# A change to a kernel

A Trainium2 kernel in raw Bass. Each change is traced through the code before it is run; then its result is given, and at the end why.

## The inputs

From the reference program:

~~~python
D_MODEL = 1024
BATCH = 1
SEQ = 256
DEPTH = 2
GRID_W = 64
CTX_LEN = 256
N_MIXERS = 3
N_MOD = 9
D_FF = 2816
MACARON_W = 0.5
NORM_EPS = 1e-6
NEG_INF = -1e9
DA_HEADS = 8
DA_HEAD_DIM = 64
DA_Q_BLOCK = 128
ROPE_BASE = 10000.0
ROPE_PAIRS = DA_HEAD_DIM // 4
NA_HEADS = 16
NA_HEAD_DIM = D_MODEL // NA_HEADS
NA_ROWS = 8
NA_COLS = 16
RW_HEAD = 64
RW_HEADS = D_MODEL // RW_HEAD
RW_DECAY_LORA = 64
RW_AAA_LORA = 64
RW_GATE_LORA = 160
RW_LN_EPS = 64e-5
RMS_EPS = 1e-6
Q_BLOCK = 128
MLA_HEADS = 4
MLA_NOPE = 64
MLA_ROPE = 32
MLA_V = 64
MLA_Q_LORA = 256
MLA_KV_LORA = 128
MLA_WIDTH = MLA_HEADS * MLA_V
ROPE_THETA = 10000.0
GDN_HEADS = 4
GDN_DK = 128
GDN_DV = 128
GDN_CONV = 4
GDN_CHUNK = 64
GDN_WIDTH = GDN_HEADS * GDN_DV
MOBA_HEADS = 4
MOBA_DH = 64
MOBA_BLOCK = 256
MOBA_TOPK = 3
MOBA_WIDTH = MOBA_HEADS * MOBA_DH
T5_BUCKETS = 32
T5_MAX_DIST = 2048
MIX_WIDTH = MLA_WIDTH + GDN_WIDTH + MOBA_WIDTH
IN_COLS = sum(IN_SIZES)
_drawn_inputs = setup_inputs
def setup_inputs(seed=0):
    out = dict(first_inputs(seed))
    for name, value in second_inputs(seed + 1).items():
        if name != "x":
            out[name + "_2"] = value
    return out
def setup_inputs(seed=0):
    import zlib
    import numpy as np
    out = dict(_drawn_inputs(seed))
    spreads = {}
    factors = {'da_subln_g': 3.15,
     'na_rpb': 5.884,
     'norm_w_2': 6.126,
     'mla_q_norm_2': 8.0,
     'mla_kv_norm_2': 8.0,
     'gdn_norm_w_2': 8.0,
     't5_table_2': 3.663,
     'final_norm_w_2': 2.808}
    for name, (base, spread) in spreads.items():
        noise = np.random.default_rng([zlib.crc32(name.encode()), seed]).standard_normal(out[name].shape)
        drawn = base * np.exp(spread * noise) if base else spread * noise
        out[name] = __import__('jax').numpy.asarray(drawn.astype(out[name].dtype))
    for name, factor in factors.items():
        out[name] = (out[name] * factor).astype(out[name].dtype)
    return out
~~~

## The kernel

This version passes the check below. Parts that the changes do not touch are left out, as marked.

~~~python
from contextlib import ExitStack, contextmanager
import numpy as np
import concourse.bass as bass
from concourse import mybir
F32 = mybir.dt.float32
F32R = mybir.dt.float32r
ALU = mybir.AluOpType
ACT = mybir.ActivationFunctionType
AX = mybir.AxisListType
P = 128
D = 1024
DC = D // P
CTX, SEQ = 256, 256
T = CTX + SEQ
TT = T // P
LAYERS = 2
N_MOD = 9
F = 2816
FC = F // P
F0 = 12
SLOT = DC * 256
EPS = 1e-6
ADA_N = 512
ADA_HEAD = 5
GRID_W = 64
ROWS = SEQ // GRID_W
NA_ROWS, NA_COLS = 8, 16
NA_H = 16
RPB_R, RPB_C = 2 * NA_ROWS - 1, 2 * NA_COLS - 1
SPAN = (ROWS - 1) * RPB_C + GRID_W
LAM_INIT = 0.2
NEG = -1e30
IN2 = 3752
MLA_H, NOPE, ROPE, MLA_QK = 4, 64, 32, 96
GH = 4
GN = GH * (SEQ // P)
LEVELS = 7
CONV = 4
TAB = 384
PAD = CONV - 1
CONST_COLS = {}
# ... lines 42 to 104 left out
CONSTS = _constants()
class Tally:
    def __init__(self):
        self.n, self.term = 0, None
    def up(self, k=1):
        self.n += k
        return self.now()
    def now(self):
        return self.n if self.term is None else self.term + self.n
class Banks(Tally):
    def __init__(self, first, count):
        super().__init__()
        self.first, self.count, self.turn = first, count, None
    def take(self):
        bank = self.first + self.n % self.count
        free = self.n // self.count
        if self.turn is not None:
            free = self.turn + free
        return bank, self.up(), free
# ... lines 124 to 126 left out
        before = [t.n for t, _ in tallies]
# ... lines 128 to 139 left out
def build(nc, A, out, const, tab_dram, rows_dram):
    with ExitStack() as ctx:
        def sb(name, shape):
            return ctx.enter_context(nc.sbuf_tensor(name, shape, F32))
        def sem(name):
            return ctx.enter_context(nc.semaphore(name))
        banks = ctx.enter_context(nc.psum_tensor("banks", [P, 8, 512], F32))
        psum = [banks[:, b, :] for b in range(8)]
        hT = sb("hT", [P, DC, T])
        with nc.sbuf_tensor("scratch", [P, 2 * DC * T], F32) as scratch:
            pass
        uR = ctx.enter_context(nc.sbuf_tensor("uR", [P, 2, DC, T], F32R))
        with nc.sbuf_tensor("gR", [P, 2, F0, T], F32R) as gR:
# ... lines 153 to 156 left out
        wh = ctx.enter_context(nc.sbuf_tensor("wh", [P, 2, SLOT], F32R))
        wl = ctx.enter_context(nc.sbuf_tensor("wl", [P, 2, SLOT], F32R))
        cst = sb("cst", [P, CONSTS.shape[1]])
        vec = sb("vec", [P, 4, P])
        mod = sb("mod", [P, LAYERS, N_MOD * DC, 2])
        coefA = sb("coefA", [P, 6, DC, 2])
        coefG = sb("coefG", [P, 6, DC, 2])
        lams = sb("lams", [P, 8])
        warm = sb("warm", [P, 1])
        stat = sb("stat", [P, 2, 32])
        diag = sb("diag", [P, T])
        half = sb("half", [P, 2, T])
        with nc.sbuf_tensor("ada_buf", [P, 768 + DC * ADA_N], F32) as ada_buf:
# ... lines 170 to 195 left out
        HH = NA_H // 2
# ... lines 197 to 199 left out
        def c(name):
            a, b = CONST_COLS[name]
            return cst[:, a:b]
# ... lines 203 to 211 left out
        def piece(store, n):
            at[0] += n
            return store[:, at[0] - n:at[0]]
        def three(ap, m):
            return ap.rearrange("p (m n) -> p m n", m=m)
# ... lines 217 to 237 left out
        XT = three(piece(big, GN * P), GN)
        Ym = three(piece(big, GN * P), GN)
        LT = three(piece(big, GN * P), GN)
# ... lines 241 to 245 left out
        EG = three(piece(yflat, GH * P), GH)
# ... lines 247 to 256 left out
        def v_norm(l, g):
            return vec[:, 0, (l * 6 + g) * DC:(l * 6 + g + 1) * DC]
        V_C, V_CC, V_NW = 96, 104, 112
        V_FIN, V_SUB, V_Q, V_KV, V_GN = 72, 80, 81, 85, 87
# ... lines 261 to 296 left out
        var_ready = sem("var_ready")
        root_ready = sem("root_ready")
# ... lines 299 to 325 left out
        block = ctx.enter_context(nc.Block())
        def da_items():
            for h in range(8):
                for t in range(TT):
                    nk = CTX if t < CTX // P else T
                    yield dict(
                        q=[bigc[64 * j:64 * j + 64, h, t * P:t * P + P] for j in range(2)],
                        k=[bigc[64 * j:64 * j + 64, 8 + h, 0:nk] for j in range(2)], nk=nk, scale=0.125,
                        v=[vtok[:, kt, h * P:h * P + P] for kt in range(nk // P)], rows=(0, P), cols=t * P)
        def na_items():
            for h in range(NA_H):
                r = 64 * (h % 2)
                for t in range(SEQ // P):
                    yield dict(
                        q=[bigc[r:r + 64, h // 2, CTX + t * P:CTX + t * P + P]], k=[bigc[r:r + 64, 8 + h // 2, :]],
                        nk=T, scale=1.0, na=(h, t),
                        v=[vtok[:, kt, h * 64:h * 64 + 64] for kt in range(TT)], rows=(r, r + 64), cols=t * P)
        def mla_items():
            for h in range(MLA_H):
                r = 64 * (h % 2)
                for t in range(2):
                    nk = (t + 1) * P
                    yield dict(q=[mq[0:MLA_QK, h, t * P:t * P + P]], k=[mk[0:MLA_QK, h, 0:nk]], nk=nk, scale=1.0,
                               bias=brev[:, 4, P * (1 - t):P * (1 - t) + nk],
                               v=[mv[:, kt, h * 64:h * 64 + 64] for kt in range(t + 1)], rows=(r, r + 64), cols=t * P)
        def moba_items():
            for h in range(4):
                r = 64 * (h % 2)
                for t in range(2):
                    nk = (t + 1) * P
                    yield dict(q=[mbq[r:r + 64, h // 2, t * P:t * P + P]], k=[mbk[r:r + 64, h // 2, 0:nk]], nk=nk,
                               scale=1.0, bias=brev[:, h, P * (1 - t):P * (1 - t) + nk],
                               v=[mbv[:, kt, h * 64:h * 64 + 64] for kt in range(t + 1)], rows=(r, r + 64),
                               cols=t * P)
        def item_base(counter, n):
            counter[0] += n
            return counter[0] - n
        HY = [(0, 256), (256, 160), (416, 256)] + [(672 + 256 * b, 256) for b in range(8)] + \
             [(2720, 8), (2728, 256), (2984, 256), (3240, 256), (3496, 256)]
        STAGES = ["ada", "ffn00", "da", "ffn01", "ffn10", "na", "ffn11", "hy0", "hy1"]
        run = STAGES
        ADA_STAGES = ("ffn00", "ffn01", "ffn10")
        ADA_TAIL = [24, 27, 30, 33]
        ADA_TAIL_FIRST = 16
        DA_STEPS = range(-8, 37)
        def da_unit(n):
            g, i = divmod(n + 8, 8)
            return (g, i) if g < 4 else (4, None)
        def da_head(n, after):
            h, r = divmod(n - 3 - after, 4)
            return h if r == 0 and 0 <= h < 8 else None
        def da_products():
            plan, taken, full = {}, 0, 0
            def take(key, counted=1):
                nonlocal taken, full
                full += counted
                plan[key] = (taken % 2, taken // 2, full)
                taken += 1
# ... lines 384 to 396 left out
        GA = da_products()
        def ada_parts(st):
            return (False, True) if st == "ffn10" else (st in ADA_STAGES,) * 2
        SIZES = []
        for st in run:
# ... lines 402 to 408 left out
        U_BEFORE_NA = 5 * 2 * DC
        U_BEFORE_HY1 = U_BEFORE_NA + 2 * DC + 4
        @block.sync
        def _(sp):
# ... lines 413 to 437 left out
            def small_tables():
                sp.wait_ge(line_ready, 1)
                sp.dma_start(tab_dram, tline).then_inc(line_out, 16)
                sp.wait_ge(line_out, 16)
            nblk = Tally()
            def block_in(s, pairs):
                b = nblk.now()
                if not isinstance(b, int) or b >= 2:
                    sp.wait_ge(w_lo, b - 1)
                nblk.up()
                for dst, src in pairs:
                    sp.dma_start(dst, src).then_inc(w_in[s], 16)
# ... lines 450 to 471 left out
            def cut(view, b, width, c0=0):
                if isinstance(b, int):
                    return view[:, :, c0 + b * width:c0 + (b + 1) * width]
                return view[:, :, bass.ds(b * width + c0, width)]
            def slot_of(s, kc, width):
                return wraw[:, s, 0:kc * width].rearrange("p (k n) -> p k n", k=kc)
            def columns(view, kc, width, c0=0):
                m = kc // 2
                return lambda s, b: [(slot_of(s, kc, width)[:, 0:m], cut(view, b, width, c0)[:, 0:m]),
                                     (slot_of(s, kc, width)[:, m:kc], cut(view, b, width, c0)[:, m:kc])]
# ... lines 482 to 487 left out
                        def gates(s, b, k0=k0):
                            slot = wraw[:, s, :].rearrange("p (k a n) -> p k a n", k=DC, a=2)
                            return [(slot[:, :, a], cut(w1, b, P, k0 * P + a * F)) for a in range(2)]
# ... lines 491 to 532 left out
            sp.wait_ge(out_done, 16)
        def rep(ap, m):
            return bass.AP(tensor=ap.tensor, offset=ap.offset, ap=[ap.ap[0], [0, m], ap.ap[1]])
        def wide(ap, m):
            return bass.AP(tensor=ap.tensor, offset=ap.offset, ap=[ap.ap[0], ap.ap[1], [0, m]])
        def shape_of(st):
            return (CTX, [1]) if st in ("ffn11", "na") else (0, [0, 1])
        SUB = {"ffn00": (0, 0), "da": (0, 1), "ffn01": (0, 2), "ffn10": (1, 0), "na": (1, 1), "ffn11": (1, 2)}
        ident, flip, ones, upto = c("ident"), c("flip"), c("ones"), c("upto")
        STEPS = MLA_QK ** -0.5
        SPREAD_AT = [2, 5, 8, 11]
        @block.tensor
        def _(pe):
# ... lines 546 to 549 left out
            def ada_mul(w, landed, value, o=psum[6]):
                n = tl["ada"].now()
                tl["ada"].up()
                pe.wait_ge(landed, value)
                if not isinstance(n, int) or n:
                    pe.wait_ge(ada_rows, n)
                for k in range(DC):
                    for j in range(4):
                        ins = mm(o[32 * j:32 * j + 32, 0:P], sc[:, k, :], w[:, k, j * P:j * P + P],
                                 start=(k == 0), stop=(k == DC - 1))
                ins.then_inc(ada_full, 1)
            def ada_turn(o=psum[7]):
                n = tl["adat"].now()
                tl["adat"].up()
                pe.wait_ge(ada_rows, n + 1)
                if not isinstance(n, int) or n:
                    pe.wait_ge(ada_added, n)
                nc.tensor.transpose(o[:, 0:P], adarow, ident).then_inc(ada_turned, 1)
            def ada_next(carries):
                if carries:
                    n = tl["ada"].now()
                    before = ADA_HEAD + (len(ADA_TAIL) if tl["ada"].n > ADA_TAIL_FIRST else 0)
                    ada_mul(adaw[ADA_HEAD - 1], ada_in[ADA_HEAD - 1], n * 16 + 16 * (2 - before))
            def bank(pool, frees):
                b, full, free = pool.take()
                if not (isinstance(free, int) and free == 0):
                    pe.wait_ge(frees[b - pool.first], free)
                return psum[b]
            def gbank():
                return bank(gemm, gemm_free)
            def sbank():
                return bank(small, small_free)
            def stats(groups, nt):
                o = sbank()
                for g, parts in enumerate(groups):
                    for t in range(nt):
                        for k, a in enumerate(parts):
                            ins = mm(o[:, g * nt + t:g * nt + t + 1], a[:, t * P:t * P + P], ones[:, 0:1],
                                     start=(k == 0), stop=(k == len(parts) - 1))
                ins.then_inc(small_full, 1)
            def spread(n):
                pe.wait_ge(diag_ready, tl["diag"].up())
                o = sbank()
                mm(o[:, 0:n], ones, diag[:, 0:n], start=True, stop=True).then_inc(small_full, 1)
            def prenorm(c0):
                o = sbank()
                for k in range(DC):
                    pe.wait_ge(sq_ready, tl["sq"].up())
                    ins = mm(o[:, 0:T - c0], ones, yT[:, k, c0:T], start=(k == 0), stop=(k == DC - 1))
                ins.then_inc(small_full, 1)
            def postnorm(c0):
                pe.wait_ge(sum_ready, tl["sum"].up())
                stats([[sqsum[:, c0:T]]], (T - c0) // P)
                spread(T - c0)
                tl["sq"].up(DC)
            def product3(o, parts):
                for n, (a, b, wait) in enumerate(parts):
                    if wait is not None:
                        pe.wait_ge(*wait)
                    mm(o, a[0], b[0], start=(n == 0), stop=False)
                    mm(o, a[0], b[1], start=False, stop=False)
                    ins = mm(o, a[1], b[0], start=False, stop=(n == len(parts) - 1))
                return ins
            def weights(s, kc, width):
                pe.wait_ge(w_lo, tl["w"].up())
                return [w[:, s, 0:kc * width].rearrange("p (k n) -> p k n", k=kc) for w in (wh, wl)]
            def both(pair, *at):
                return [x[(slice(None), *at)] for x in pair]
            u2 = (uR[:, 0], uR[:, 1])
            g2 = (gR[:, 0], gR[:, 1])
            def out_proj(src, c0, kc, width, blocks, ready, r0):
                with repeat(pe, blocks // 4, (gemm, 4 * width // P), (tl["w"], 4)) as i:
                    for b in range(4):
                        w = weights(b % 2, kc, width)
                        for j in range(width // P):
                            o = gbank()
                            first = b == 0 and j == 0
                            product3(o[:, 0:T - c0],
                                     [(both(w, k, slice(j * P, j * P + P)), both(src, k, slice(c0, T)),
                                       (ready, r0 + k + 1) if first else None)
                                      for k in range(kc)]).then_inc(gemm_full, 1)
# ... lines 631 to 646 left out
                def turn(i, it):
                    pe.wait_ge(probn_ready, tl["probn"].up())
                    o = sbank()
                    for kt in range(it["nk"] // P):
                        ins = nc.tensor.transpose(o[:, kt * P:kt * P + P], probn[:, i % 2, kt * P:kt * P + P], ident)
                    ins.then_inc(small_full, 1)
                def values(i, it):
                    if i % 4 == 0:
                        b, full, free = opsum.take()
                        obank[0] = psum[b]
                        if opsum.n > 2:
                            pe.wait_ge(o_taken, opsum.n - 2)
                    pe.wait_ge(probT_ready, tl["probT"].up())
                    r0, r1 = it["rows"]
                    for kt, v in enumerate(it["v"]):
                        ins = mm(obank[0][r0:r1, it["cols"]:it["cols"] + P], v, probT[:, i % 2, kt, :],
                                 start=(kt == 0), stop=(kt == len(it["v"]) - 1))
                    ins.then_inc(pv_done, 1)
# ... lines 665 to 681 left out
                def ga(*key):
                    slot, before, _ = GA[key]
                    if before:
                        pe.wait_ge(ga_free[slot], before)
                    return psum[slot]
# ... lines 687 to 759 left out
                def step_v(k=1):
                    pe.wait_ge(v_hyb, tl["vh"].up(k))
                def step_a(k=1):
                    pe.wait_ge(a_act, tl["aa"].up(k))
# ... lines 764 to 884 left out
                def tiles(f):
                    o = gbank()
                    for h in range(GH):
                        pairs = f(h)
                        for k, (a, b) in enumerate(pairs):
                            ins = mm(o[:, h * P:h * P + P], a, b, start=(k == 0), stop=(k == len(pairs) - 1))
                    ins.then_inc(gemm_full, 1)
# ... lines 892 to 939 left out
            for st in run:
                c0, streams = shape_of(st)
                if st.startswith("ffn"):
# ... lines 943 to 945 left out
                    for part, kc in enumerate((F0, FC - F0)):
                        carries = ada_parts(st)[part]
                        ada = [(tl["ada"], 1), (tl["adat"], 1)] if carries else []
                        with repeat(pe, kc // 2, (gemm, 4), (tl["w"], 2), *ada) as i:
                            for s in range(2):
# ... lines 951 to 953 left out
                                for a in range(2):
                                    o = gbank()
                                    first = part == 0 and s == 0 and a == 0
                                    product3(o[:, 0:T - c0],
                                             [(both(w, k, slice(a * P, a * P + P)), both(u2, k, slice(c0, T)),
                                               (u_ready, u0 + len(streams) * (k + 1)) if first else None)
                                              for k in range(DC)]).then_inc(gemm_full, 1)
                            ada_next(carries)
# ... lines 962 to 966 left out
                    postnorm(c0)
                elif st == "da":
                    prenorm(0)
                    da_heads()
# ... lines 971 to 973 left out
                    postnorm(c0)
                elif st == "na":
                    prenorm(0)
                    u0 = tl["u"].n
# ... lines 978 to 990 left out
                    with repeat(pe, 2, (gemm, 8), (tl["w"], 2)) as i:
                        for s in range(2):
                            w = weights(s, DC, 256)
                            for t in range(TT):
                                o = gbank()
                                product3(o[:, 0:256], [(both(u2, k, slice(t * P, t * P + P)), both(w, k), None)
# ... lines 997 to 1002 left out
                    postnorm(c0)
                elif st.startswith("hy"):
                    hybrid(int(st[2]))
            prenorm(CTX)
            pe.wait_ge(v_hyb, tl["vh"].up())
            for t in range(2):
                for g in range(2):
# ... lines 1010 to 1013 left out
                    ins.then_inc(gemm_full, 1)
        @block.scalar
        def _(act):
            gemm, small = Banks(0, 4), Banks(4, 2)
            own = Tally()
            tl = {k: Tally() for k in ("h", "var", "n", "g", "gm", "sq", "negm", "probn", "pv", "o", "vh", "aa", "head",
                                       "yadd", "w0", "w1", "split", "ada")}
            def do(ins, *signals):
                ins.then_inc(act_step, 1)
                act.wait_ge(act_step, own.up())
                for s in signals:
                    act.sem_inc(s, 1)
            A_ = nc.scalar.activation
            def product(pool=None):
                pool = pool or gemm
                b, full, _ = pool.take()
                act.wait_ge(gemm_full if pool is gemm else small_full, full)
                return psum[b], (gemm_free if pool is gemm else small_free)[b - pool.first]
            def ada_load(carries, n, i):
                if carries:
                    l, c = divmod(n, N_MOD * D // ADA_N)
                    act.dma_start(adaw[ADA_HEAD - 1], ada_cols[l][:, :, bass.ds(i * ADA_N + c * ADA_N, ADA_N)]).then_inc(ada_in[ADA_HEAD - 1], 16)
            def ada_out(o=psum[6], *free):
                n = tl["ada"].now()
                tl["ada"].up()
                act.wait_ge(ada_full, n + 1)
                if not isinstance(n, int) or n:
                    act.wait_ge(ada_turned, n)
                do(A_(adarow, o[:, 0:P], ACT.Copy), ada_rows, *free)
            def warm_root():
                do(A_(warm[:, :], c("ones")[:, 0:1], ACT.Sqrt))
            def root(n):
                act.wait_ge(var_ready, tl["var"].up())
                do(A_(stat[:, 0, 0:n], stat[:, 0, 0:n], ACT.Sqrt), root_ready)
            def root_wide(streams):
                for s in streams:
                    act.wait_ge(var_ready, tl["var"].up())
                    r = rstd[:, s * CTX:s * CTX + SEQ]
                    do(A_(r, r, ACT.Sqrt), root_ready)
            def squares(c0):
                for k in range(DC):
                    act.wait_ge(h_ready, tl["h"].up())
                    A_(yT[:, k, c0:T], hT[:, k, c0:T], ACT.Square).then_inc(sq_ready, 1)
            def shift(l, sub, streams):
                for k in range(DC):
                    for s in streams:
                        act.wait_ge(n_ready, tl["n"].up())
                        a = slice(s * CTX, s * CTX + SEQ)
                        A_(uR[:, 0, k, a], yT[:, k, a], ACT.Identity,
                           bias=mod[:, l, 3 * sub * DC + k, s:s + 1]).then_inc(uh_ready, 1)
            def lead(s, n=SLOT):
                act.wait_ge(gemm_full, gemm.now())
                act.wait_ge(w_in[s], tl["w0" if s == 0 else "w1"].up(32))
                tl["split"].up()
                do(A_(wh[:, s, 0:n], wraw[:, s, 0:n], ACT.Copy), w_hi)
            def lead_next():
                b = tl["split"].n
                if b < len(SIZES):
                    lead(b % 2, SIZES[b])
            def split_heads(c0):
                for k in range(DC):
                    split_head(k, c0)
            def split_head(k, c0):
                act.wait_ge(head_ready, tl["head"].up())
                A_(uR[:, 0, k, c0:T], bigc[:, k, c0:T], ACT.Copy).then_inc(uh_ready, 1)
            def attention(items, spread_at=()):
                items = list(items)
                def exps(i, it):
                    act.wait_ge(negm_ready, tl["negm"].up())
                    if i >= 2:
                        act.wait_ge(probn_ready, tl["probn"].now() + i - 1)
                    for j in range(len(it["q"])):
                        o, free = product()
                        do(A_(prob[:, i % 2, j, 0:it["nk"]], o[:, 0:it["nk"]], ACT.Exp, bias=negm[:, i % 2, 1, j:j + 1],
                              scale=it["scale"], accum_out=rsum[:, i % 2, 0, j:j + 1]), free)
                    act.sem_inc(exp_ready, 1)
                def turned(i, it):
                    o, free = product(small)
                    if i >= 2:
                        act.wait_ge(pv_done, tl["pv"].now() + i - 1)
                    nk = it["nk"]
                    do(A_(probT[:, i % 2, 0:nk // P, :], o[:, 0:nk].rearrange("p (a n) -> p a n", n=P), ACT.Copy),
                       free, probT_ready)
# ... lines 1097 to 1108 left out
                def tail_load(p):
                    l, m = divmod(ADA_TAIL_FIRST + p, N_MOD * D // ADA_N)
                    act.dma_start(adaw[-1],
                                  ada_cols[l][:, :, m * ADA_N:(m + 1) * ADA_N]).then_inc(ada_in[-1], 16)
# ... lines 1113 to 1161 left out
                def step_v(k=1):
                    act.wait_ge(v_hyb, tl["vh"].up(k))
# ... lines 1164 to 1244 left out
                def keep(dst):
                    o, free = product()
                    do(A_(dst, o[:, :].rearrange("p (a n) -> p a n", n=P), ACT.Copy), free, a_act)
# ... lines 1248 to 1272 left out
            act.wait_ge(lam_exp, 1)
            do(A_(lams[:, 2:4], lams[:, 0:2], ACT.Exp), lam_exp)
            for n in range(ADA_HEAD):
                ada_out()
            for b in range(2):
                lead_next()
            for st in run:
                c0, streams = shape_of(st)
                if st in SUB:
                    l, sub = SUB[st]
                    squares(0 if st == "na" else c0)
                    root_wide([0, 1] if st == "na" else streams)
                    small.up()
                    shift(l, sub, [0, 1] if st == "na" else streams)
                if st.startswith("ffn"):
                    w = T - c0
# ... lines 1289 to 1315 left out
                    for k in range(DC):
# ... lines 1317 to 1319 left out
                        lead_next()
                    root((T - c0) // P)
                    small.up(2)
                elif st in ("da", "na"):
                    if st == "da":
                        da_heads()
                    for which, q0 in enumerate((c0, 0) if st == "na" else ()):
                        with repeat(act, 2, (gemm, 4), (own, 6), (tl["w0"], 32), (tl["w1"], 32), (tl["split"], 2)) as i:
                            for s in range(2):
                                for j in range(2):
                                    o, free = product()
                                    do(A_(bigc[:, bass.ds(i * 4 + (8 * which + 2 * s + j), 1), q0:T],
                                          o[:, 0:T - q0].rearrange("p (a n) -> p a n", a=1), ACT.Copy,
                                          scale=0.125 if st == "na" and which == 0 else 1.0), free, qkv_ready)
                                lead(s)
                    if st == "na":
                        with repeat(act, 2, (gemm, 8), (own, 2), (tl["w0"], 32), (tl["w1"], 32), (tl["split"], 2)) as i:
                            for s in range(2):
                                gemm.up(4)
                                lead(s)
                        attention(na_items())
                        warm_root()
                        split_heads(c0)
                    for k in range(DC):
                        o, free = product()
                        do(A_(yT[:, k, c0:T], o[:, 0:T - c0], ACT.Copy))
                        do(A_(bigc[:, DC + k, c0:T], o[:, 0:T - c0], ACT.Square), free, sq_ready)
                        if k % 2 == 1:
                            lead_next()
                    root((T - c0) // P)
                    small.up(2)
                elif st.startswith("hy"):
                    hybrid(int(st[2]))
            squares(CTX)
            root_wide([1])
            small.up()
            for t in range(2):
                for g in range(2):
                    o, free = product()
                    do(A_(stage[:, t, g * 512:(g + 1) * 512], o[:, :], ACT.Copy), free)
            act.sem_inc(out_ready, 1)
        @block.vector
        def _(dve):
            gemm, small = Banks(0, 4), Banks(4, 2)
            own = Tally()
            tl = {k: Tally() for k in ("root", "silu", "exp", "pv", "aa", "sq", "split", "uh", "gh", "ada")}
            V = nc.vector
            def do(ins, *signals):
                ins.then_inc(vec_step, 1)
                dve.wait_ge(vec_step, own.up())
                for s in signals:
                    dve.sem_inc(s, 1)
            def product(pool=None):
                pool = pool or gemm
                b, full, _ = pool.take()
                dve.wait_ge(gemm_full if pool is gemm else small_full, full)
                return psum[b], (gemm_free if pool is gemm else small_free)[b - pool.first]
            def ada_add(o=psum[7], *free):
                n = tl["ada"].now()
                tl["ada"].up()
                dve.wait_ge(ada_turned, n + 1)
                m = mods[:, 4 * n:4 * n + 4, :] if isinstance(n, int) else mods[:, bass.ds(n * 4, 4), :]
                do(V.tensor_tensor(m, m, o[:, 0:P].rearrange("p (a n) -> p a n", n=32)[:, :, 0:2], ALU.add),
                   ada_added, *free)
            def coef_in(l, sub):
                m = mod[:, l]
                do(stt(coefA[:, 3 * l + sub], m[:, (3 * sub + 1) * DC:(3 * sub + 2) * DC, :], 1.0,
                       wide(v_norm(l, 2 * sub), 2), ALU.add, ALU.mult))
            def coef_out(l, sub):
                m = mod[:, l]
                do(stt(coefG[:, 3 * l + sub], m[:, (3 * sub + 2) * DC:(3 * sub + 3) * DC, :], 1.0 if sub == 1 else 0.5,
                       wide(v_norm(l, 2 * sub + 1), 2)))
            def norm_stats(n, means):
                o, free = product(small)
                for a, b, inv, eps in means:
                    do(V.tensor_scalar(stat[:, 0, a:b], o[:, a:b], inv, eps, ALU.mult, ALU.add))
                dve.sem_inc(free, 1)
                dve.sem_inc(var_ready, 1)
                dve.wait_ge(root_ready, tl["root"].up())
                do(V.reciprocal(stat[:, 1, 0:n], stat[:, 0, 0:n]))
            def diagonal(a, nt):
                do(V.tensor_tensor(diag[:, 0:nt * P].rearrange("p (a n) -> p a n", n=P), rep(ident, nt),
                                   wide(stat[:, 1, a:a + nt], P), ALU.mult), diag_ready)
            def spread(a, nt):
                diagonal(a, nt)
                return product(small)
            def spreads(firsts, nt, use):
                for n, a in enumerate(firsts):
                    if n == 0:
                        diagonal(a, nt)
                    r, free = product(small)
                    if n + 1 < len(firsts):
                        diagonal(firsts[n + 1], nt)
                    use(n, r, free)
            def stt(out_, in0, scalar, in1, op0=ALU.mult, op1=ALU.mult):
                return V.scalar_tensor_tensor(out=out_, in0=in0, scalar=scalar, in1=in1, op0=op0, op1=op1)
            def stream_norm(c0, streams):
                o, free = product(small)
                for s in streams:
                    a = s * CTX
                    do(V.tensor_scalar(rstd[:, a:a + SEQ], o[:, a - c0:a - c0 + SEQ], 1.0 / D, EPS, ALU.mult, ALU.add),
                       var_ready)
                dve.sem_inc(free, 1)
                for s in streams:
                    dve.wait_ge(root_ready, tl["root"].up())
                    r = rstd[:, s * CTX:s * CTX + SEQ]
                    do(V.reciprocal(r, r))
            def prenorm(i6, c0, streams):
                stream_norm(c0, streams)
                l, sub = i6 // 3, i6 % 3
                parts = [(k, s) for k in range(DC) for s in streams]
                for n in range(len(parts) + 2):
                    if n < len(parts):
# ... lines 1433 to 1441 left out
            def rest(s, n=SLOT):
                dve.wait_ge(w_hi, tl["split"].up())
                do(V.tensor_tensor(wl[:, s, 0:n], wraw[:, s, 0:n], wh[:, s, 0:n].bitcast(F32), ALU.subtract), w_lo)
            def rest_next():
                b = tl["split"].n
                if b < len(SIZES):
                    rest(b % 2, SIZES[b])
            def residual(i6, c0, streams, chunks, squares):
                for k in range(DC):
                    chunks(k)
# ... lines 1452 to 1465 left out
                for k in range(DC + 1):
                    if k < DC:
                        for s in streams:
                            a = slice(s * CTX, s * CTX + SEQ)
                            stt(yT[:, k, a], yT[:, k, a], coefG[:, i6, k, s:s + 1],
                                r[:, s * CTX - c0:s * CTX - c0 + SEQ]).then_inc(vec_step, 1)
                            scaled.append(own.up())
                    if k:
                        dve.wait_ge(vec_step, scaled[k * len(streams) - 1])
                        V.tensor_tensor(hT[:, k - 1, c0:T], hT[:, k - 1, c0:T], yT[:, k - 1, c0:T],
                                        ALU.add).then_inc(h_ready, 1)
                dve.sem_inc(free, 1)
            def split_heads(k, c0):
                dve.wait_ge(uh_ready, tl["uh"].up())
                V.tensor_tensor(uR[:, 1, k, c0:T], bigc[:, k, c0:T], uR[:, 0, k, c0:T].bitcast(F32),
                                ALU.subtract).then_inc(on_ready, 1)
            def attention(items, take, spread_at=(), use=None):
                items = list(items)
                def turns(i):
                    return small.n + i + sum(j < i for j in spread_at)
                def table(i, it):
                    h, t = it["na"]
                    if i >= 2:
                        dve.wait_ge(gemm_full, gemm.n)
                    m = maskb[:, t, :].rearrange("p (r n) -> p r n", r=ROWS)
                    raw = rawb[t][h // HH][:, h % HH, 0:1]
                    raw = bass.AP(tensor=raw.tensor, offset=raw.offset, ap=[raw.ap[0], [RPB_C, ROWS], [1, GRID_W]])
                    do(V.tensor_tensor(m, raw, rep(c("win"), ROWS), ALU.mult))
                    do(V.tensor_tensor(m, m, rep(c("notwin"), ROWS), ALU.add), bias_ready)
                def peak(i, it):
                    for j in range(len(it["q"])):
                        o, _ = product()
                        do(V.reduce_max(negm[:, i % 2, 0, j:j + 1], o[:, 0:it["nk"]], AX.X))
                    n = len(it["q"])
                    do(V.tensor_scalar(negm[:, i % 2, 1, 0:n], negm[:, i % 2, 0, 0:n], -it["scale"], None, ALU.mult),
                       negm_ready)
                def normalise(i, it):
                    n, nk, b = len(it["q"]), it["nk"], i % 2
                    dve.wait_ge(exp_ready, tl["exp"].up())
                    do(V.reciprocal(rsum[:, b, 1, 0:n], rsum[:, b, 0, 0:n]))
                    if i >= 2:
                        dve.wait_ge(small_full, turns(i - 2) + 1)
                    if n == 2:
                        do(V.tensor_scalar(lams[:, 5:6], rsum[:, b, 1, 1:2], lams[:, 4:5], None, ALU.mult))
                        do(V.tensor_scalar(prob[:, b, 1, 0:nk], prob[:, b, 1, 0:nk], lams[:, 5:6], None, ALU.mult))
                        do(stt(probn[:, b, 0:nk], prob[:, b, 0, 0:nk], rsum[:, b, 1, 0:1], prob[:, b, 1, 0:nk],
                               ALU.mult, ALU.add), probn_ready)
# ... lines 1513 to 1515 left out
                def output(i):
                    if i % 4 == 3:
                        dve.wait_ge(pv_done, tl["pv"].now() + i + 1)
                        take(i // 4, psum[6 + obank[0] % 2])
                        obank[0] += 1
                if "na" in items[0]:
                    table(0, items[0])
                    table(1, items[1])
                peak(0, items[0])
                for i, it in enumerate(items):
                    if i + 2 < len(items) and "na" in it:
                        table(i + 2, items[i + 2])
                    if i + 1 < len(items):
# ... lines 1529 to 1542 left out
            def da_heads():
                items = list(da_items())
                exp0, pv0 = tl["exp"].n, tl["pv"].n
                for n in DA_STEPS:
# ... lines 1547 to 1552 left out
                    if 0 <= n < len(items):
                        b, nk = n % 2, items[n]["nk"]
                        dve.wait_ge(exp_ready, exp0 + n + 1)
                        do(V.reciprocal(rsum[:, b, 1, 1:2], rsum[:, b, 0, 1:2]))
                        do(stt(lams[:, 5:6], rsum[:, b, 1, 1:2], lams[:, 4:5], sums1[:, n:n + 1]))
                        if n >= 2:
                            dve.wait_ge(tr_full, n - 1)
                        do(stt(probn[:, b, 0:nk], prob[:, b, 1, 0:nk], lams[:, 5:6], prob[:, b, 0, 0:nk], ALU.mult, ALU.add),
                           probn_ready)
                    h = da_head(n, 5)
                    if h is not None:
                        slot, _, full = GA["spread", h]
                        dve.wait_ge(ga_full, full)
                        do(stt(bigc[:, h, :], bigc[:, h, :], lams[:, 6:7], psum[slot]), ga_free[slot], head_ready)
                    h = da_head(n, 2)
                    if h is not None:
                        dve.wait_ge(pv_done, pv0 + 4 * h + 4)
                        do(V.tensor_copy(bigc[:, h, :], psum[7]), o_taken, o_ready)
                    h = da_head(n, 4)
                    if h is not None:
                        dve.wait_ge(root_ready, tl["root"].up())
                        do(V.reciprocal(stat[:, 1, 0:TT], stat[:, 0, 0:TT]))
                        diagonal(0, TT)
                    if i is not None:
                        if 2 <= i < 6:
                            slot, _, full = GA["rot", n]
                            x = bigc[:, 8 * (i // 4) + 2 * g + i % 2, CTX:T]
                            dve.wait_ge(ga_full, full)
                            do(V.tensor_tensor(half[:, 0, 0:SEQ], psum[slot][:, 0:SEQ], c("sin"), ALU.mult), ga_free[slot])
                            do(V.tensor_tensor(x, x, c("cos"), ALU.mult))
                            do(V.tensor_tensor(x, x, half[:, 0, 0:SEQ], ALU.add), rope_ready)
                        if i >= 4:
                            slot, _, full = GA["unit", n]
                            dve.wait_ge(ga_full, full)
                            do(V.tensor_copy(vtok[:, i - 4, g * 256:g * 256 + 256], psum[slot][:, 0:256]), ga_free[slot], v_ready)
                        if i in (1, 3, 7):
                            rest_next()
                    h = da_head(n, 3)
                    if h is not None:
                        slot, _, full = GA["stats", h]
                        es = sums1[:, h * TT:(h + 1) * TT]
                        do(stt(es, es, EPS, es))
                        dve.wait_ge(ga_full, full)
                        do(stt(stat[:, 0, 0:TT], psum[slot][:, 0:TT], 1.0 / P, es, ALU.mult, ALU.add), ga_free[slot], var_ready)
                    for h in range(8):
                        if n == max(24 + h, 4 * h + 8):
# ... lines 1599 to 1606 left out
            def hybrid(l):
                def step_a(k=1):
                    dve.wait_ge(a_act, tl["aa"].up(k))
# ... lines 1610 to 1621 left out
                def convolve(k):
                    for j in range(CONV):
                        w = vec[:, 3, (l * CONV + j) * 12 + k:(l * CONV + j) * 12 + k + 1]
                        x = convin[:, k, j:j + SEQ]
                        if j == 0:
                            do(V.tensor_scalar(cvo[:, k, :], x, w, None, ALU.mult))
                        else:
                            do(stt(cvo[:, k, :], x, w, cvo[:, k, :], ALU.mult, ALU.add))
                for n in range(len(HY)):
                    if 3 <= n <= 8:
                        o, free = product()
                        do(V.tensor_copy(convin[:, 2 * (n - 3):2 * (n - 3) + 2, PAD:PAD + SEQ],
                                         o[:, :].rearrange("p (a n) -> p a n", a=2)), free)
                    elif n == 11:
                        o, free = product()
                        do(V.tensor_copy(gs[:, 0:2, :], o[:, 0:16].rearrange("p (a n) -> p a n", a=2)), free)
                    elif n == 14:
                        o, free = product()
                        do(V.tensor_copy(mbv, o[:, :].rearrange("p (a n) -> p a n", a=2)), free)
# ... lines 1641 to 1646 left out
                def g2(j):
                    return gs[:, j, :].rearrange("p (a n) -> p a n", a=2)
                do(V.tensor_tensor(g2(3), ab, rep(galog[:, l, 1, :], 2), ALU.add))
                do(V.tensor_scalar(gs[:, 4, :], gs[:, 3, :], -1.0, None, ALU.mult))
                do(V.tensor_scalar(gs[:, 5, :], gs[:, 3, :], 0.0, None, ALU.max))
# ... lines 1652 to 1683 left out
                do(V.tensor_scalar(gs[:, 7, :], gs[:, 7, :], 1.0, None, ALU.add))
                do(V.reciprocal(gs[:, 2, :], gs[:, 7, :]))
                do(V.tensor_copy(gB, wide(gs[:, 9, :], P)), v_hyb)
                def take(k, o):
                    gate = (mgate if k < 2 else cgate)[:, k % 2, :]
                    do(V.tensor_tensor(yc[:, (0, 1, 6, 7)[k], :], o[:, 0:SEQ], gate, ALU.mult), o_taken)
                def scale_qk(p, r, free):
                    x = cvo[:, 2 * p:2 * p + 2, :]
                    do(stt(x, x, P ** -0.5 if p < 2 else 1.0, r[:, :].rearrange("p (a n) -> p a n", a=2)), free, v_hyb)
# ... lines 1693 to 1711 left out
                for t in range(2):
                    o, free = product()
                    x = LT[:, 4 * t:4 * t + 4, :]
                    do(V.tensor_tensor(x, o[:, :].rearrange("p (a n) -> p a n", n=P), DTm[:, 4 * t:4 * t + 4, :],
                                       ALU.mult), free)
                    do(V.tensor_tensor(x, x, rep(c("strict"), 4), ALU.mult))
                dve.sem_inc(v_hyb, 1)
                for t in range(2):
# ... lines 1720 to 1726 left out
                dve.sem_inc(v_hyb, 1)
                do(V.tensor_tensor(Xm, Ym, rep(c("low0"), GN), ALU.mult))
                do(stt(Xm, Xm, -1.0, rep(ident, GN), ALU.mult, ALU.add))
                gemm.up(2)
                step_a(2)
                def level(m):
                    a = CONST_COLS["lowT"][0] + m * P
                    return rep(cst[:, a:a + P], GN)
                do(V.tensor_tensor(XT, LT, level(0), ALU.mult))
                do(stt(XT, XT, -1.0, rep(ident, GN), ALU.mult, ALU.add))
                do(V.tensor_tensor(LmT, LT, level(1), ALU.mult), v_hyb)
                for m in range(1, LEVELS):
# ... lines 1739 to 1758 left out
                step_a(2)
                norm_stats(8, [(0, 8, 1.0 / P, EPS)])
                def rest_of(k):
                    dve.wait_ge(uh_ready, tl["uh"].up())
                    V.tensor_tensor(uR[:, 1, k:k + 2, CTX:T], yc[:, k:k + 2, :],
                                    uR[:, 0, k:k + 2, CTX:T].bitcast(F32), ALU.subtract).then_inc(u_ready, 1)
                def scale_out(p, r, free):
                    x = oraw[:, 2 * p:2 * p + 2, :]
                    do(stt(x, x, vec[:, 1, V_GN + l:V_GN + l + 1], r[:, :].rearrange("p (a n) -> p a n", a=2)), free)
                    do(V.tensor_tensor(yc[:, 2 + 2 * p:4 + 2 * p, :], x, gz[:, 2 * p:2 * p + 2, :], ALU.mult), v_hyb)
                spreads([0, 4], 4, scale_out)
                for k in (0, 6, 2, 4):
                    rest_of(k)
                for b in range(4):
                    o, free = product()
                    x = hT[:, 2 * b:2 * b + 2, CTX:T]
                    do(V.tensor_tensor(x, x, o[:, :].rearrange("p (a n) -> p a n", a=2), ALU.add), free, h_ready,
                       h_ready)
                    rest_next()
            dve.sem_inc(g_ready, 2)
            do(V.memset(ada_buf[:, 0:DC * 32], 0.0))
            do(V.memset(t5w[0:32, 4:5], 0.0))
            do(V.memset(t5w[32:33, :], 1.0), t5_set)
            o, free = product(small)
            for j, r in enumerate((128, 89, 72, 96)):
                do(V.tensor_copy(vec[:, j, 0:r], o[:, j * P:j * P + r]))
            dve.sem_inc(free, 1)
            dve.sem_inc(vec_ready, 1)
            for l in range(LAYERS):
                do(V.tensor_copy(mod[:, l], wide(vec[:, 1 + l, 0:N_MOD * DC], 2)))
            for k in range(DC):
                o, free = product()
                do(V.tensor_copy(hT[:, k, :], o[:, :]), free, h_ready)
            o, free = product(small)
            do(V.tensor_copy(tline, o[0:5, 0:TAB]), free, line_ready)
            dve.wait_ge(lam_in, 16)
            for j in range(2):
                do(V.tensor_tensor_reduce(half[:, 0, 0:64], lamv[:, 128 * j:128 * j + 64],
                                          lamv[:, 128 * j + 64:128 * j + 128], 1.0, 0.0, ALU.mult, ALU.add,
                                          lams[:, j:j + 1]))
            dve.sem_inc(lam_exp, 1)
            dve.wait_ge(lam_exp, 2)
            do(V.tensor_tensor(lams[:, 4:5], lams[:, 3:4], lams[:, 2:3], ALU.subtract))
            do(V.tensor_scalar(lams[:, 4:5], lams[:, 4:5], -LAM_INIT, None, ALU.add))
            do(V.tensor_scalar(lams[:, 6:7], vec[:, 1, V_SUB:V_SUB + 1], 1.0 - LAM_INIT, None, ALU.mult))
            for n in range(ADA_HEAD - 1):
                ada_add()
            coef_in(0, 0)
            for b in range(2):
                rest_next()
            for st in run:
                c0, streams = shape_of(st)
                if st in SUB:
                    l, sub = SUB[st]
                    both = st == "na"
                    prenorm(3 * l + sub, 0 if both else c0, [0, 1] if both else streams)
                    tl["sq"].up(DC)
                if st.startswith("ffn"):
# ... lines 1817 to 1839 left out
                    if st == "ffn00":
                        coef_out(0, 0)
                        coef_in(0, 1)
                        coef_out(0, 1)
                    elif st == "ffn01":
                        for sb_ in range(2):
                            coef_in(1, sb_)
                        coef_out(1, 0)
                    elif st == "ffn10":
                        ada_add()
                        coef_out(1, 1)
                        coef_in(1, 2)
                        coef_out(1, 2)
                    def add(k):
                        o, free = product()
                        do(V.tensor_tensor(yT[:, k, c0:T], yT[:, k, c0:T], o[:, 0:w], ALU.add), free, y_added)
                    residual(3 * l + sub, c0, streams, add, sqT)
                elif st in ("da", "na"):
                    if st == "da":
                        da_heads()
                        coef_in(0, 2)
                        coef_out(0, 2)
                    else:
# ... lines 1863 to 1867 left out
                        with repeat(dve, 2, (gemm, 8), (own, 10), (tl["split"], 2)) as i:
                            for s in range(2):
                                for t in range(TT):
                                    o, free = product()
                                    do(V.tensor_copy(vtok[:, t, bass.ds(i * 512 + s * 256, 256)], o[:, 0:256]), free, v_ready)
                                rest(s)
                        dve.wait_ge(rawb_in, 16 * 8)
                        def take(k, o):
                            do(V.tensor_copy(bigc[:, k, CTX:T], o[:, 0:SEQ]), o_taken, head_ready)
# ... lines 1877 to 1886 left out
INS = ["x", "c", "ctx", "c_ctx", "ada_w", "ada_b", "norm_g", "ffn_w_in", "ffn_w_out", "da_w_in", "da_w_out",
# ... lines 1888 to 1890 left out
def kernel(**inputs):
# ... lines 1892 to 1895 left out
    for name in INS:
        a = np.ascontiguousarray(inputs[name])
        arrays[f"in_{name}"] = a
        A[name] = nc.dram_tensor(f"in_{name}", a.shape, F32, kind="ExternalInput").ap()
    arrays["in_constants"] = CONSTS
    const = nc.dram_tensor("in_constants", CONSTS.shape, F32, kind="ExternalInput").ap()
    tab = nc.dram_tensor("distance_lines", (5, TAB), F32).ap()
    out = nc.dram_tensor("out_rows", (1, SEQ, D), F32, kind="ExternalOutput").ap()
    rows = nc.dram_tensor("adaln_rows", (LAYERS, 2, N_MOD * D), F32).ap()
# ... lines 1905 to 1908 left out
~~~

## The check

Each version is built for the chip and then run in the instruction-level simulator with its race detector on. The run must end, and the outputs must be finite and agree with the reference within bounds. A version can fail by a data race, a semaphore race, a deadlock, NaN or inf, wrong values, a read of memory that it has not written, or a refusal by the build. The simulator fills memory that was never written with NaN and refuses most reads of bytes that still belong to an earlier tile. The race detector takes semaphore waits and drains, with what follows from them, as order. Queue order serves between TensorE's matmuls and transposes, except in the row-tile case below; on another engine it does not order a compute instruction's write after an earlier compute instruction's read, whatever the distance. It also counts as data races, when nothing orders them, two engines on one PSUM bank and 32-partition quadrant, reads included; two matmuls from different row tiles of one tiling mode into one bank and quadrant; and two Pool instructions in which different Q7 cores both read or both write the same 16 partitions, the cores being counted from each operand's start partition. A wait on an engine's compute instruction covers its earlier compute instructions. Most reads of SBUF or PSUM bytes last written under another tensor's name are refused, padding included.

## Change 1, to the kernel above

~~~diff
--- before.py
+++ after.py
@@ -1044,7 +1044,6 @@
                 do(A_(warm[:, :], c("ones")[:, 0:1], ACT.Sqrt))
             def root(n):
                 act.wait_ge(var_ready, tl["var"].up())
-                do(A_(stat[:, 0, 0:n], stat[:, 0, 0:n], ACT.Sqrt), root_ready)
             def root_wide(streams):
                 for s in streams:
                     act.wait_ge(var_ready, tl["var"].up())
@@ -1358,6 +1357,23 @@
                     o, free = product()
                     do(A_(stage[:, t, g * 512:(g + 1) * 512], o[:, :], ACT.Copy), free)
             act.sem_inc(out_ready, 1)
+        @block.gpsimd
+        def _(pool):
+            def root(n):
+                pool.wait_ge(var_ready, var.up())
+                nc.gpsimd.tensor_scalar(stat[:, 1, 0:n], stat[:, 0, 0:n], -0.5, None, ALU.pow).then_inc(root_ready, 1)
+            var = Tally()
+            for st in run:
+                c0, streams = shape_of(st)
+                if st in SUB:
+                    var.up(len([0, 1] if st == "na" else streams))
+                    if st == "da":
+                        for h in range(8):
+                            root(TT)
+                    root((T - c0) // P)
+                elif st.startswith("hy"):
+                    var.up()
+                    root(4); root(16); root(8)
         @block.vector
         def _(dve):
             gemm, small = Banks(0, 4), Banks(4, 2)
@@ -1396,7 +1412,6 @@
                 dve.sem_inc(free, 1)
                 dve.sem_inc(var_ready, 1)
                 dve.wait_ge(root_ready, tl["root"].up())
-                do(V.reciprocal(stat[:, 1, 0:n], stat[:, 0, 0:n]))
             def diagonal(a, nt):
                 do(V.tensor_tensor(diag[:, 0:nt * P].rearrange("p (a n) -> p a n", n=P), rep(ident, nt),
                                    wide(stat[:, 1, a:a + nt], P), ALU.mult), diag_ready)
@@ -1571,7 +1586,6 @@
                     h = da_head(n, 4)
                     if h is not None:
                         dve.wait_ge(root_ready, tl["root"].up())
-                        do(V.reciprocal(stat[:, 1, 0:TT], stat[:, 0, 0:TT]))
                         diagonal(0, TT)
                     if i is not None:
                         if 2 <= i < 6:
~~~

### Trace

1. The diff, hunk by hunk.
- Scalar `root(n)`: loses `do(A_(stat[:, 0, 0:n], ..., ACT.Sqrt), root_ready)`, which touched `stat` row 0, one `act_step` count and one `root_ready` count. Its wait on `var_ready` stays.
- New `@block.gpsimd`: waits on `var_ready`, reads `stat[:, 0, 0:n]`, writes `stat[:, 1, 0:n]` with `ALU.pow` -0.5, and increments `root_ready` on completion.
- Vector `norm_stats`: loses the reciprocal from `stat` row 0 to row 1.
- Vector `da_heads`: loses the same reciprocal over `0:TT`.

2. Arithmetic. The old path was sqrt in place on row 0, then reciprocal into row 1. The new path is x to the power -0.5, directly into row 1. `diagonal` reads `stat[:, 1, a:a + nt]`, so its input has the same meaning. Row 0 now keeps the variance. The printed lines read row 0 nowhere after the root; each use rewrites it first. In `norm_stats` the argument is a scaled sum of squares plus eps. In `da_heads` it is `stats / P + es`, where `es` is EPS times a squared sum. Both are positive, so pow gives no NaN. The values agree up to rounding.

3. Operand legality. `stat = sb("stat", [P, 2, 32])` is an SBUF float32 tensor. The Trainium skill states that GPSIMD cannot access PSUM; neither operand is in PSUM. The largest n is 16, within 32 columns. Both operands start at partition 0, so every core reads and writes its own 16 partitions. The argument order matches `V.tensor_scalar(x, in, 1.0, None, ALU.add)`. The Trainium skill does not say whether Pool takes `pow`; no printed line forbids it, and this is a residual risk.

4. Does Pool's count of `var_ready` match Vector's increments? `stream_norm` signals once per stream.
- `ffn00`: streams [0, 1], so counts 1 and 2 are skipped by `var.up(2)`; `root(4)` then waits for 3.
- `da`: counts 4 and 5 are skipped; eight `root(TT)` wait for 6 to 13, one per `do(stt(stat[:, 0, 0:TT] ...), ..., var_ready)` in `da_heads`; the residual root waits for 14.
- `ffn01` and `ffn10`: three each, reaching 17 and 20.
- `na`: prenorm runs over [0, 1], as `var.up(len([0, 1]...))` says: 21 and 22. The root waits for 23 with n = 2.
- `ffn11`: streams [1]: 24, then 25 with n = 2.
- `hy0`: one skip to 26, then 27, 28 and 29; `hy1` ends at 33.
The final `root_wide([1])` uses 34, which Pool does not need. No printed count disagrees.

5. Hybrid widths 4, 16 and 8. The printed `norm_stats(8, [(0, 8, 1.0 / P, EPS)])` matches the last one. The earlier two calls lie in left-out parts of `hybrid`. A width of 16 fits Q and K over GN = 8 each, but these two are not shown. Residual's call is also hidden; the Scalar call `root((T - c0) // P)` has the width used by Pool.

6. Two engines now increment `root_ready`: Scalar in `root_wide`, Pool in `root`. Can one stand in for the other? In `ffn00` Scalar raises it to 1 and 2. Vector waits for 1 and 2 in `stream_norm` before it can reach the residual's `dve.sem_inc(var_ready, 1)`, the third. Only then can Pool raise 3. Vector waits for 3, and the next prenorm's `var_ready` comes after it, so Scalar's next increment follows Pool's. Each handover passes through a Vector wait on the exact total. The middle trip in `da_heads` is head 3: `da_head(n, 3)` gives n = 18 for its signal, and `da_head(n, 4)` gives n = 19 for its wait. Head 4 signals at 22. There is strict alternation, so no semaphore race follows.

7. Can Scalar's lagging wait hurt? Scalar still takes `tl["var"].up()` per root, so its next `root_wide` asks for the right count. Vector may now pass a root while Scalar is still before its wait. `var_ready` only rises, from one engine, and the wait is a `wait_ge`; a late wait passes.

8. Memory order of `stat`. Row 0: Vector's write goes through `do`, which waits on `vec_step` before signalling `var_ready`; Pool waits for that signal. Vector's next write to row 0 follows its `root_ready` wait, which covers Pool's read. Row 1: Pool's increment is attached to its instruction, and the Trainium skill states that Pool's completion means the writes have landed in SBUF on all eight cores. `diagonal` reads after the wait. Pool's next write of row 1 waits on a later `var_ready`; Vector's reads by `do(V.tensor_tensor(diag ...))` have completed by then. In `spreads`, all diagonals are issued before the following norm's signal. Consecutive Pool instructions are ordered by the same chain, so the warning about the cores running apart does not bite.

9. What else did Scalar's `root_ready` give Vector? It covered earlier Scalar instructions. Vector's residual rewrites `yT`, which Scalar copied and squared. In `da` and `na` Scalar's copy is waited by `do`, and `do(... ACT.Square), free, sq_ready)` signals after completion. Vector's `sq` tally, advanced by DC after prenorm, points to a wait per chunk in residual; that wait line is left out. The sums that feed `stats` need all eight squares anyway, so such a wait per chunk would order them. In `da_heads`, the stats wait on `ga_full` similarly follows the squaring of the head. In the last hybrid norm, `step_a(2)` stands before `norm_stats(8...)`. Earlier hybrid places are partly hidden.

10. Step counters. The removed `do` calls take each `then_inc` and its `own.up()` together. The printed `repeat` blocks with (own, 6), (own, 2) and (own, 10) contain no root: in the last, two trips of four copies and one `rest` give 10. The counts stand.

11. Deadlock? Pool waits only on Vector, and Vector's wait for each root is met by Pool's matching one. Scalar's waits need counts that Vector gives. No cycle appears. The Tally `var` is assigned before the first call of `root`, so the closure resolves. No other Pool block is printed.

12. Weighing: no fault follows from the printed lines. The riskiest new access is Pool's write of `stat[:, 1, 0:n]` against Vector's read in `diagonal`, closed by `dve.wait_ge(root_ready, tl["root"].up())` ahead and by the next `var_ready` behind. The doubts left are the hidden hybrid order and lost Scalar cover there, then `pow` on Pool. The forecast is a pass.

Verdict before the run: it passes the check (chance of passing: 80 in 100).

### Result

The version was refused by the build.

~~~text
AssertionError: tensor_scalar on nc.gpsimd: op0=pow and op1=bypass must each be one of bypass, add, subtract, mult, max, min, is_equal, is_gt, is_ge, is_le, is_lt, the Pool engine's TENSOR_SCALAR op set (neuron-cc: NCC_IXCG966 "Instruction engine check failed (Pool)"; a bit-vector op pair is a Vector-engine-only form there, NCC_IBIR766). not_equal and the bit-vector ops run on nc.vector.tensor_scalar; divide, pow, mod and abs_max on neither engine's tensor_scalar
  line 1919, in kernel: build(nc, A, out, const, tab, rows)
  line 1360, in build: @block.gpsimd
  line 1373, in _: root((T - c0) // P)
  line 1364, in root: nc.gpsimd.tensor_scalar(stat[:, 1, 0:n], stat[:, 0, 0:n], -0.5, None, ALU.pow).then_inc(root_ready, 1)
~~~

## Trying a fix

The build refuses `op0=pow` in `nc.gpsimd.tensor_scalar`; the `None` operand gives `op1=bypass`, which is allowed. The traceback's `root((T - c0) // P)` is the first root, in `ffn00`. The new line with `ALU.pow` sets it off, and step 3 left it only as a doubt. The message bars pow and divide from Vector's `tensor_scalar` too. The repair is to give the inverse root from mult and add, on Pool, so that Scalar's Sqrt and Vector's reciprocal stay removed. A seed from the exponent bits, read and written as int32, and three Newton rounds `y * (1.5 - 0.5 * x * y * y)` supply it. Each dependent Pool instruction needs a semaphore wait. Columns from 16 of `stat` row 1 hold the intermediate, as the largest width is 16.

~~~diff
--- before.py
+++ after.py
@@ -297,4 +297,5 @@
         var_ready = sem("var_ready")
         root_ready = sem("root_ready")
+        pool_step = sem("pool_step")
         diag_ready = sem("diag_ready")
         n_ready = sem("n_ready")
@@ -1360,8 +1361,20 @@
         @block.gpsimd
         def _(pool):
+            G = nc.gpsimd
+            I32 = mybir.dt.int32
+            var, own = Tally(), Tally()
+            def do(ins):
+                ins.then_inc(pool_step, 1)
+                pool.wait_ge(pool_step, own.up())
             def root(n):
                 pool.wait_ge(var_ready, var.up())
-                nc.gpsimd.tensor_scalar(stat[:, 1, 0:n], stat[:, 0, 0:n], -0.5, None, ALU.pow).then_inc(root_ready, 1)
-            var = Tally()
+                x, y, z = stat[:, 0, 0:n], stat[:, 1, 0:n], stat[:, 1, 16:16 + n]
+                do(G.tensor_scalar(y.bitcast(I32), x.bitcast(I32), -0.5, 1597463007.0, ALU.mult, ALU.add))
+                for _ in range(3):
+                    do(G.tensor_tensor(z, y, y, ALU.mult))
+                    do(G.tensor_tensor(z, z, x, ALU.mult))
+                    do(G.tensor_scalar(z, z, -0.5, 1.5, ALU.mult, ALU.add))
+                    do(G.tensor_tensor(y, y, z, ALU.mult))
+                pool.sem_inc(root_ready, 1)
             for st in run:
                 c0, streams = shape_of(st)
~~~

Only mult and add remain on Pool, both in the message's list. Three rounds bring the seed's error of a few percent to float32 rounding, and `pool_step` orders every step before `root_ready` rises. New risks are the int32 views, the free use of columns 16 to 31 and one more semaphore. The hybrid's left-out norms and lost Scalar order could still hide a second fault. A pass is more likely than not. Chance of passing: 70 in 100.

The patched version passed the check.

The pass confirms the refused op was the only fault that this check showed, and that the inverse root can stay on Pool; nothing was run on a chip. It cures the fault, since no op outside the set is left; each root now takes thirteen Pool instructions in place of one, and the version takes one more semaphore and scratch columns of `stat`. That columns 16 to 31 hold nothing else rests on left-out lines. "the `None` operand gives `op1=bypass`" is imprecise: `None` stands in the place of the second scalar, and the call leaves op1 out; the message lists it as bypass.

## Why change 1 failed

The deciding rule comes from the message: both ops of a `tensor_scalar` on `nc.gpsimd` must belong to the set that the Pool engine accepts for it, and the build asserts this while it traces the block. Before the change no printed line issues a `tensor_scalar` on `nc.gpsimd`: the inverse root came from a Scalar `ACT.Sqrt` and a Vector `reciprocal`, which do not fall under that set.

On a chip. The build refuses this version, so no program exists and nothing reaches a chip.

The trace in hindsight. Step 3 went wrong. It took the argument order from a Vector call and closed the op with "no printed line forbids it, and this is a residual risk." Legality was thereby assumed, and step 12 ranked it last among the doubts. The forecast of a pass in step 12 was false.

The printed code held a warning, though not the rule. Every `tensor_scalar` printed in the kernel before the change uses `mult`, `add` or `max`, and no line there uses `ALU.pow`. That is grounds for doubt only; the op set itself is stated by the message.

The `var_ready` counts of step 4, up to 33 for Pool and 34 for `root_wide([1])`, recount correctly from the printed loop. The patched version keeps the handover through `var_ready` and `root_ready`, and its pass agrees with steps 6 to 8.

To carry over. When a change moves arithmetic to another engine or into another instruction, check each ALU op against the set that this instruction accepts on that engine; where the op is missing, leave that step to an engine and instruction that have it, or build the value from ops in the set and order each dependent step.
